# A change to a kernel

A Trainium2 kernel in raw Bass. Each change is traced through the code before it is run; then its result is given, and at the end why.

## The inputs

From the reference program:

~~~python
D_MODEL = 1024
BATCH = 1
SEQ = 2048
DEPTH = 1
DEC_BATCH = 1
DEC_SEQ = 64
PAST_LEN = 1024
CHUNK = 64
N_BRANCH = 4
W_BR = D_MODEL // 2
GMLP_CHUNK = 128
GMLP_HEADS = 4
GMLP_HD = W_BR // GMLP_HEADS
CONV_K = 31
POOL_WINDOWS = (2, 4, 8, 16)
POOL_GROUPS = len(POOL_WINDOWS)
POOL_GD = W_BR // POOL_GROUPS
POOL_STATE = max(POOL_WINDOWS) - 1
SHORT_K = 3
N_PARTS = 12
N_IN = N_PARTS * W_BR + N_BRANCH * D_MODEL
SPLITS = tuple(W_BR * i for i in range(1, N_PARTS + 1))
EPS = 1e-6
kernel_name = 'hybrid_gated_branch_streaming_step'
_drawn_inputs = setup_inputs
def setup_inputs(seed: int = 0) -> dict:
    key = jax.random.key(seed)
    ks = jax.random.split(key, 22)
    n = jax.random.normal
    f32 = jnp.float32
    return {
        'x_prompt': n(ks[0], (BATCH, SEQ, D_MODEL), f32),
        'x_sample': n(ks[1], (DEC_BATCH, DEC_SEQ, D_MODEL), f32),
        'state_conformer_conv': 0.5 * n(ks[2], (DEPTH, DEC_BATCH, CONV_K - 1, W_BR), f32),
        'state_pool': n(ks[3], (DEPTH, DEC_BATCH, POOL_STATE, W_BR), f32),
        'state_short_conv': 0.5 * n(ks[4], (DEPTH, DEC_BATCH, SHORT_K - 1, W_BR), f32),
        'g_pre': 1.0 + 0.05 * n(ks[5], (DEPTH, D_MODEL), f32),
        'g_post': 1.0 + 0.05 * n(ks[6], (DEPTH, D_MODEL), f32),
        'w_in': n(ks[7], (DEPTH, D_MODEL, N_IN), f32) * D_MODEL ** -0.5,
        'b_gate': 0.02 * n(ks[8], (DEPTH, N_BRANCH * D_MODEL), f32),
        'ln_v_g': 1.0 + 0.05 * n(ks[9], (DEPTH, W_BR), f32),
        'ln_v_b': 0.02 * n(ks[10], (DEPTH, W_BR), f32),
        'w_s': n(ks[11], (DEPTH, GMLP_HEADS, GMLP_CHUNK, GMLP_CHUNK), f32) * GMLP_CHUNK ** -0.5,
        'b_s': 1.0 + 0.1 * n(ks[12], (DEPTH, GMLP_HEADS, GMLP_CHUNK), f32),
        'conv_b_w': n(ks[13], (DEPTH, CONV_K, W_BR), f32) * CONV_K ** -0.5,
        'conv_b_bias': 0.02 * n(ks[14], (DEPTH, W_BR), f32),
        'ln_b_g': 1.0 + 0.05 * n(ks[15], (DEPTH, W_BR), f32),
        'ln_b_b': 0.02 * n(ks[16], (DEPTH, W_BR), f32),
        'pool_w': n(ks[17], (DEPTH, POOL_GROUPS, POOL_GD, POOL_GD), f32) * POOL_GD ** -0.5,
        'pool_scale': 1.0 + 0.1 * n(ks[18], (DEPTH, W_BR), f32),
        'conv_d_w': n(ks[19], (DEPTH, SHORT_K, W_BR), f32) * SHORT_K ** -0.5,
        'w_branch': n(ks[20], (DEPTH, N_BRANCH, W_BR, D_MODEL), f32) * W_BR ** -0.5,
        'w_out': n(ks[21], (DEPTH, D_MODEL, D_MODEL), f32) * D_MODEL ** -0.5,
    }
def setup_inputs(seed=0):
    import zlib
    import numpy as np
    out = dict(_drawn_inputs(seed))
    spreads = {}
    factors = {'state_short_conv': 8.768,
     'b_gate': 8.0,
     'ln_v_b': 2.725,
     'conv_b_bias': 6.788,
     'ln_b_g': 3.954,
     'ln_b_b': 23.286,
     'state_pool': 3.302,
     'pool_scale': 3.015,
     'b_s': 3.374}
    for name, (base, spread) in spreads.items():
        noise = np.random.default_rng([zlib.crc32(name.encode()), seed]).standard_normal(out[name].shape)
        drawn = base * np.exp(spread * noise) if base else spread * noise
        out[name] = __import__('jax').numpy.asarray(drawn.astype(out[name].dtype))
    for name, factor in factors.items():
        out[name] = (out[name] * factor).astype(out[name].dtype)
    return out
~~~

## The kernel

This version passes the check below. Parts that the changes do not touch are left out, as marked.

~~~python
import concourse.bass as bass
from concourse import mybir
F32 = mybir.dt.float32
F32R = mybir.dt.float32r
ALU = mybir.AluOpType
ACT = mybir.ActivationFunctionType
P = 128
DM = 1024
WB = 512
SEQ = 2048
DEC = 64
KT = DM // P
CT = WB // P
CK = 31
CH = CK - 1
PH = 15
SH = 2
EPS = 1e-6
BLK = 512
NBLK = SEQ // BLK
WMAX = BLK + DEC
RING = 4
# ... lines 23 to 26 left out
UNIT0, MAIN0 = {}, {}
_u = _m = 0
for _n, _c in SECTIONS:
    UNIT0[_n], MAIN0[_n] = _u, _m
    _u += _c
    _m += _c // 2 if _n[0] == "G" else _c
UPB, MAIN = _u, _m
NU = UPB * NBLK
SEVEN = [("D", 8), ("G1", 4), ("G2", 4), ("Z", 2), ("G3", 4)]
PAIRS = [(n, q) for n, c in SEVEN for q in range(c)]
PAIR_TILE = [MAIN0["G2b"] if (n, q) == ("G2", 3) else MAIN0[n] + 2 * q for n, q in PAIRS]
PAIR_CHUNK = [0]
for _n, _q in PAIRS:
    PAIR_CHUNK.append(PAIR_CHUNK[-1] + (9 if _n[0] == "G" else 7))
NPAIR = len(PAIRS)
NCHUNK = PAIR_CHUNK[-1]
# ... lines 43 to 48 stand in the diff
BRANCHES = [2, 0, 3, 1]
OUTBUF = [0, 1, 0, 1]
COLS = {}
_o = 0
for _n, _c in [("b_gate", 4 * KT), ("conv_w", CT * CK), ("conv_bias", CT), ("ln_g", CT), ("ln_b", CT),
               ("pool_scale", CT), ("short_w", CT * 3), ("g_pre", KT), ("g_post", KT),
# ... lines 55 to 63 left out
def side_jobs():
    first, k = {}, 0
# ... lines 66 to 69 left out
    for j in range(NBLK):
        last = j == NBLK - 1
        for name, n in [("Y", 2 if j else 0), ("P", CT), ("M", CT), ("L", 3),
                        ("H", 0 if last else 2)]:
            first[name, j + (name == "H")] = k
            k += n
    for half in range(2):
        first["Y", NBLK + half] = k
        k += 2
# ... lines 79 to 85 stand in the diff
        n = 4
        for s in shape[1:]:
            n *= s
        if addr is None:
            addr = at[0]
            at[0] += (n + 31) // 32 * 32
# ... lines 92 to 107 stand in the diff
    split_main = nc.dram_tensor("split_main", (MAIN, P, 2, DM), F32).ap()
    split_branch = nc.dram_tensor("split_branch", (4 * KT, P, 2, WB), F32).ap()
    GL = CH + BLK + CH + DEC
    glu = sb("glu", [P, CT, GL])
    cb = sb("cb", [P, CT, WMAX])
    mg_lo, mg_hi = (sb(n, [P, CT, WMAX], F32R, addr=at[0] - o) for n, o in
                    (("mg_lo", (CT * GL + CT * WMAX) * 4), ("mg_hi", CT * WMAX * 4)))
    merged_hi, merged_lo = [out_hi[0], mg_hi], [out_lo[0], mg_lo]
    EL = PH + BLK + PH + DEC + 2
    a = at[0]
    merged = sb("merged", [P, KT, WMAX])
    yT = sb("yT", [P, KT, WMAX], addr=a)
    v_smp = sb("v_smp", [P, WB], addr=a)
    a += CT * WMAX * 4
    win_a = sb("win_a", [P, EL], addr=a)
    pooled = [sb(f"pooled{b}", [P, WMAX], addr=a + EL * 4 + b * WMAX * 4) for b in range(2)]
# ... lines 124 to 129 stand in the diff
    sig = [sb(f"sig{b}", [P, WMAX]) for b in range(2)]
    zc = [sb(f"zc{b}", [P, WMAX]) for b in range(2)]
    a = at[0]
    ext = [sb(f"ext{b}", [P, EL]) for b in range(2)]
    sq_x = sb("sq_x", [P, WMAX], addr=a)
    sq_y = sb("sq_y", [P, WMAX], addr=a + EL * 4)
# ... lines 136 to 139 left out
    mean_dm = sb("mean_dm", [P, 2])
# ... lines 141 to 150 left out
    stats = sb("stats", [P, 8, 6])
    mv = sb("mv", [P, 8, 2])
    msq = sb("msq", [P, 8])
    rstd = sb("rstd", [P, 8])
# ... lines 155 to 157 left out
    part = CT * WMAX // 2 * 4
# ... lines 159 to 165 left out
    acc = nc.alloc_psum_tensor("acc", [P, 2, 2, 512], F32).ap()
    side = nc.alloc_psum_tensor("side", [P, 2, 1024], F32).ap()
    sem = nc.alloc_semaphore
    w_landed = [sem(f"w_landed{s}") for s in range(RING)]
    w_hi_done, w_lo_done = sem("w_hi_done"), sem("w_lo_done")
    first_loaded = sem("first_loaded")
    mean_set, xg_hi_done, xg_ready = sem("mean_set"), sem("xg_hi_done"), sem("xg_ready")
    pre_ready, raw_sig_ready = sem("pre_ready"), sem("raw_sig_ready")
    split_stored = [sem(f"split_stored{s}") for s in range(RING)]
    const_loaded, const_ready, halo_zeroed = sem("const_loaded"), sem("const_ready"), sem("halo_zeroed")
    acc_done = sem("acc_done")
    acc_free = [sem(f"acc_free{s}") for s in range(2)]
    side_done, side_free = sem("side_done"), sem("side_free")
    z_sig_ready, sig_used = sem("z_sig_ready"), sem("sig_used")
    cpy_used, ext_used = sem("cpy_used"), sem("ext_used")
    vn_ready, pooled_ready, sums_ready = sem("vn_ready"), sem("pooled_ready"), sem("sums_ready")
    res_ready, merge_ready = sem("res_ready"), sem("merge_ready")
    xs_ready, h_hi_done, h_ready = sem("xs_ready"), sem("h_hi_done"), sem("h_ready")
    h_odd_ready = sem("h_odd_ready")
    sq_ready, sumsq_ready, diag_ready = sem("sq_ready"), sem("sumsq_ready"), sem("diag_ready")
    msq_ready, rstd_ready = sem("msq_ready"), sem("rstd_ready")
    ln_ready, lnsig_ready = sem("ln_ready"), sem("lnsig_ready")
    x_loaded = [sem(f"x_loaded{b}") for b in range(KT // 2)]
# ... lines 189 to 194 stand in the diff
    chunk_landed = [sem(f"chunk_landed{c}") for c in range(CHUNKS)]
    chunk_done, p1_copied = sem("chunk_done"), sem("p1_copied")
    pair_summed, pair_sig, pair_used = sem("pair_summed"), sem("pair_sig"), sem("pair_used")
    states_ready, states_stored, v_stored = sem("states_ready"), sem("states_stored"), sem("v_stored")
    def width(j):
        return WMAX if j == NBLK - 1 else BLK
    def tiles(j):
        return [(0, WMAX // 2), (WMAX // 2, WMAX // 2)] if j == NBLK - 1 else [(0, BLK)]
    def n_tok(j):
        return BLK // P + (1 if j == NBLK - 1 else 0)
# ... lines 205 to 219 left out
        for t0, n, c0 in segments(j, hist):
# ... lines 221 to 229 left out
    def f(ap):
        return ap.bitcast(F32)
    TPB = BLK // P
# ... lines 233 to 239 left out
    HALF = WMAX // 2
# ... lines 241 to 254 left out
                    return (j - 1) * len(SUM_AT) + n, it - at_
        return None, None
    def unrolled(eng, j, start, end, body):
        if j:
            for i in range(start, end):
# ... lines 260 to 266 stand in the diff
    def v_tile(t):
        return side[:, t // 2, t % 2 * 512:t % 2 * 512 + WB]
    def load_x(eng, j):
        for b in range(KT // 2):
            eng.dma_start(xr[:, 2 * b:2 * b + 2, 0:width(j)],
                          x_t[:, 2 * b:2 * b + 2, j * BLK:j * BLK + width(j)]).then_inc(x_loaded[b], 16)
# ... lines 273 to 281 left out
    def _(sp):
        def raw_load(u, r, src, n):
            if not isinstance(u, int) or u >= RING:
                sp.wait_ge(w_lo_done, u - RING + 1)
            sp.dma_start(w_raw[r % RING][:, 0:n], src).then_inc(w_landed[r % RING], 16)
        def split_store(u, r, dst, n):
            sp.wait_ge(w_lo_done, u + 1)
            sp.dma_start(dst, f(w_pair[r % RING])[:, :, 0:n]).then_inc(split_stored[r % RING], 16)
        def split_load(u, r, src, n):
            sp.wait_ge(acc_done, u - RING + 1)
            sp.dma_start(f(w_pair[r % RING])[:, :, 0:n], src).then_inc(w_landed[r % RING], 16)
# ... lines 293 to 296 left out
        def split_rows(m):
            return split_main[bass.ds(m, 1), :, :, :].rearrange("o p a n -> (o p) a n")
# ... lines 299 to 302 left out
        for name, count in SECTIONS:
# ... lines 304 to 333 left out
            if name == "B":
                for dst, src in [(bs_bc[:, :, :], bs_rows.partition_broadcast(P)),
                                 (ws[:, :, :], ws_t), (tmp[:, 0:P], mask_t), (poolw[:, :, :], pool_w),
                                 (smp_g[:, :, :], st_conv), (smp_c[:, :, :], st_pool), (smp_d[:, :, :], st_short)]:
                    sp.dma_start(dst, src).then_inc(const_loaded, 16)
# ... lines 339 to 342 left out
        for r in range(4):
            sp.wait_ge(split_stored[r], 16 * (UPB // RING))
        def s_load(q):
            if q == 0:
                sp.wait_ge(w_lo_done, UPB)
            else:
                sp.wait_ge(s_stored, 32 * q)
            for t in range(2):
                sp.dma_start(w_raw[t][:, :], raw_rows(PAIR_TILE[q] + t)).then_inc(s_loaded, 16)
        def s_store(q):
            sp.wait_ge(s_lo_done, 2 * q + 2)
            for n, part in enumerate((s_hi, s_lo)):
                sp.dma_start(s_parts[q, :, n, :], f(part)).then_inc(s_stored, 16)
        def load_chunk(n, src):
            if n >= CHUNKS:
                sp.wait_ge(chunk_done, n - CHUNKS + 1)
            else:
                sp.wait_ge(acc_done, (NBLK - 1) * UPB + UNIT0["D"] - RING + n // 2 + 1)
            sp.dma_start(f(chunk[n % CHUNKS]), src).then_inc(chunk_landed[n % CHUNKS], 16)
        def load_pair(p):
# ... lines 363 to 367 left out
                srcs += [split_branch[GATED[name][0] * KT + 2 * q + t, :, :, :] for t in range(2)]
            for c, src in enumerate(srcs):
                load_chunk(PAIR_CHUNK[p] + c, src)
        def last_chunk(slot):
            return max(n for n in range(NCHUNK) if n % CHUNKS // 2 == slot)
# ... lines 373 to 385 stand in the diff
                        u = u0 + i * 4 + r
                        if phase == 0 and r == 0:
                            s_load(q)
                        if phase == 1 and r == 2:
                            s_store(q)
                        if name[0] == "G" and r % 2:
                            src, n = split_branch_rows(GATED[name][0] * KT + GATED[name][1] + i * 2 + r // 2), WB
                        elif name[0] == "G":
# ... lines 394 to 409 stand in the diff
            pool.wait_ge(w_hi_done, u + 1)
            s = r % RING
            pool.tensor_tensor(w_lo[s][:, 0:n], w_raw[s][:, 0:n], f(w_hi[s])[:, 0:n],
                               ALU.subtract).then_inc(w_lo_done, 1)
        def tick(u, r, like):
# ... lines 415 to 434 left out
        def power(n, rows=P):
            powers[0] += 1
            pool.wait_ge(msq_ready, powers[0])
            pool.tensor_tensor(rstd[0:rows, 0:n], msq[0:rows, 0:n], nhalf[0:rows, 0:n],
                               ALU.pow).then_inc(rstd_ready, 1)
# ... lines 440 to 445 left out
        def h_part(j, k):
            pool.wait_ge(h_hi_done, j * KT + k + 1)
            w = width(j)
            pool.tensor_tensor(h_lo[:, k, 0:w], xr[:, k, 0:w], f(h_hi)[:, k, 0:w], ALU.subtract).then_inc(h_ready, 1)
# ... lines 450 to 452 left out
        for j in range(NBLK):
            last = j == NBLK - 1
            for name, count in SECTIONS:
# ... lines 456 to 489 left out
                elif name == "G2":
                    each(pool, 0, n - 1, body)
                    for r in range(4):
                        tick(u0 + 4 * n - 4 + r, r, u0 + 4 * n - 4 + r)
                        if r == 1:
                            power(TPB + 1)
                else:
                    first = int(name == "G3" and not last)
                    if first:
                        body(0)
# ... lines 500 to 507 stand in the diff
            s = r % RING
            act.wait_ge(w_landed[s], (u // RING + 1) * 16 if isinstance(u, int) else u)
            act.activation(w_hi[s][:, 0:n], w_raw[s][:, 0:n], ACT.Copy).then_inc(w_hi_done, 1)
        def tick(j, u, r, like):
            if j or isinstance(u, int) and u + AHEAD >= UPB:
# ... lines 513 to 515 left out
            if not isinstance(u, int) or u >= 1:
                act.wait_ge(acc_done, u)
# ... lines 518 to 520 left out
            act.wait_ge(w_landed[s], (u - r) * (16 // RING) + ((r + AHEAD) // RING + 1) * 16)
            act.activation(w_hi[s][:, 0:n], w_raw[s][:, 0:n], ACT.Copy).then_inc(w_hi_done, 1)
        def done(u):
            act.wait_ge(acc_done, u + 1)
        def s_cast(j, it, r):
            q, phase = s_pair(j, it)
            if phase == 0 and r == 0:
                act.wait_ge(s_summed, q + 1)
                for t in range(2):
                    act.activation(s_hi[:, t * DM:(t + 1) * DM], w_raw[2 + t][:, :], ACT.Copy).then_inc(s_hi_done, 1)
        T_ORDER = (1, 2, 4, 3)
        def t_cast(n):
            act.wait_ge(t_summed, n + 1)
            act.activation(t_hi[T_ORDER[n]][:, :, :], t_sum[T_ORDER[n]][:, :, :], ACT.Copy).then_inc(t_hi_done, 1)
        def copy_p1(p):
# ... lines 536 to 539 left out
            act.wait_ge(chunk_done, PAIR_CHUNK[p] + 1)
            act.activation(c22, banks(p)[0], ACT.Copy).then_inc(p1_copied, 1)
# ... lines 542 to 547 left out
        def seven_pairs():
            for p, (name, q) in enumerate(PAIRS):
# ... lines 550 to 553 left out
                if name == "D" and q % 2:
                    act.wait_ge(pair_summed, 6 * p + 6)
                    act.activation(sig[0][:, :], zc[1][:, :], ACT.Sigmoid).then_inc(pair_sig, 1)
                elif name != "D":
                    for t in range(2):
# ... lines 559 to 561 left out
                        act.activation(sig[t][:, :], zc[t][:, :], ACT.Sigmoid, bias=bias).then_inc(pair_sig, 1)
# ... lines 563 to 565 left out
        def sigmoid(j, u, r, q, par, ready, bias=0.0):
            done(u)
            if not isinstance(q, int) or q >= 2:
                act.wait_ge(sig_used, q - 1)
            act.activation(tv(sig[par], j), accv(r % 2, j), ACT.Sigmoid, bias=bias).then_inc(ready, 1)
        def sigmoid_and_copy(j, u, r, q, par, bias=0.0):
            sigmoid(j, u, r, q, par, z_sig_ready, bias)
            act.activation(tv(zc[par], j), accv(r % 2, j), ACT.Copy).then_inc(acc_free[r % 2], 1)
        def load_xres(j):
            act.dma_start(xr[:, :, 0:width(j)], x_t[:, :, j * BLK:j * BLK + width(j)]).then_inc(xres_loaded, 16)
        def store_y(j, g):
            a, b = Y_GROUPS[g]
            act.wait_ge(y_ready, j * KT + b)
            act.dma_start(y_t[:, a:b, j * BLK:j * BLK + width(j)], xr[:, a:b, 0:width(j)]).then_inc(y_stored, 16)
        def h_part(j, k):
            act.wait_ge(xs_ready, j * KT + k + 1)
            w = width(j)
            act.activation(h_hi[:, k, 0:w], xr[:, k, 0:w], ACT.Copy).then_inc(h_hi_done, 1)
        for dst, src in [(col[:, :], cols), (ident[:, :], ident_in)]:
# ... lines 585 to 589 left out
        for k in range(KT):
            act.wait_ge(x_loaded[k // 2], 16)
            act.activation(xg_hi(k), xr[:, k, 0:BLK], ACT.Copy, scale=c1("g_pre", k)).then_inc(xg_hi_done, 1)
        hi(1, 1, DM)
        for k in range(KT):
            act.activation(merged[:, k, 0:BLK], xr[:, k, 0:BLK], ACT.Square).then_inc(sq_ready, 1)
# ... lines 596 to 602 left out
        for j in range(NBLK):
            last = j == NBLK - 1
            ub = j * UPB
            q0 = j * 64
# ... lines 607 to 630 left out
            for r in range(4):
                tick(j, u0 + r, r, u0 + r)
                done(u0 + r)
                if last and r == 3:
                    act.activation(v_smp[0:DEC, :], acc[0:DEC, 1, 0, :], ACT.Copy).then_inc(acc_free[1], 1)
                else:
                    act.drain().then_inc(acc_free[r % 2], 1)
            u0 = ub + UNIT0["C"]
            for r in range(8):
# ... lines 640 to 642 left out
                if r % 4 < 2:
# ... lines 644 to 649 left out
                    ins.then_inc(acc_free[r % 2], 1)
# ... lines 651 to 654 left out
            for r in range(8):
# ... lines 656 to 658 left out
                if r % 2 == 0:
# ... lines 660 to 662 left out
                    act.activation(tv(cpy[c % 2], j), accv(0, j), ACT.Copy).then_inc(acc_free[0], 1)
# ... lines 664 to 666 left out
                if last and r == 1:
                    act.wait_ge(vn_ready, j + 1)
                    act.dma_start(v_s, lnv_g_bc[0:DEC, :]).then_inc(v_stored, 16)
# ... lines 670 to 688 left out
            def body_d(i, par, like):
                for r in range(4):
                    u = u0 + i * 4 + r
                    tick(j, u, r, u0 + like * 4 + r)
                    if r == 0:
                        done(u)
                        act.wait_ge(cpy_used, i + (j * 8 + 4 - 1))
                        act.activation(tv(cpy[par], j), accv(0, j), ACT.Copy).then_inc(acc_free[0], 1)
# ... lines 697 to 700 left out
            if last:
                act.wait_ge(sig_used, q0 + 20)
# ... lines 703 to 711 left out
            for r in range(0 if last else 4):
                tick(j, u0 + r, r, u0 + r)
                act.wait_ge(ln_ready, j * CT + r + 1)
                act.wait_ge(sig_used, q0 + 38 + 2 * r - 1)
# ... lines 716 to 718 left out
                act.wait_ge(sig_used, q0 + 38 + 2 * r)
                act.activation(tv(sig[1], j), accv(r % 2, j), ACT.Sigmoid).then_inc(z_sig_ready, 1)
                act.activation(tv(zc[1], j), accv(r % 2, j), ACT.Copy).then_inc(acc_free[r % 2], 1)
            if not last:
                gates("G2b", 46)
# ... lines 724 to 739 stand in the diff
                                    (conv_s, smp_g), (pool_s, smp_c), (short_s, smp_d)][u - u0 - 1]
                        act.dma_start(dst, src[:, :, :]).then_inc(states_stored, 16)
                break
            for r in range(8):
                u = u0 + r
                tick(j, u, r, u)
                done(u)
                act.wait_ge(sig_used, q0 + 56 + r - 1)
                act.activation(tv(sig[r % 2], j), accv(r % 2, j), ACT.Square).then_inc(sq_ready, 1)
                act.activation(tv(yT[:, r, :], j), accv(r % 2, j), ACT.Copy,
# ... lines 750 to 768 stand in the diff
            if j == NBLK - 1:
                ins = dve.tensor_scalar(msq[0:rest, full:full + 1], side[0:rest, k % 2, full:full + 1], EPS, None,
                                        ALU.add)
            ins.then_inc(msq_ready, 1)
            msqs[0] += 1
# ... lines 774 to 780 stand in the diff
                dve.drain()
                dve.tensor_tensor(rstd_lo[:, 0:n], rstd[:, 0:n], f(rstd_hi)[:, 0:n], ALU.subtract)
                dve.drain()
                parts = [(diag_hi, f(rstd_hi)), (diag_lo, rstd_lo)]
            for dst, src in parts:
# ... lines 786 to 788 left out
        def rstd_rows(j, k, half=False, split=True):
            rstd_sum(j, k, half)
            rstd_diag(j, half, split)
        def add_square(dst, sq, w, first):
            if first:
                dve.tensor_copy(dst[:, 0:w], sq[:, 0:w])
            else:
                dve.tensor_tensor(dst[:, 0:w], dst[:, 0:w], sq[:, 0:w], ALU.add)
# ... lines 797 to 800 left out
        def y_chunk(j, m, job):
# ... lines 802 to 804 left out
            dve.tensor_tensor(xr[:, m, 0:w], xr[:, m, 0:w], yT[:, m, 0:w], ALU.add).then_inc(y_ready, 1)
        def ready_at(s, half):
            dve.wait_ge(acc_free[s], half + 1)
# ... lines 808 to 832 left out
        def w_low(u):
            dve.wait_ge(w_hi_done, u + 1)
            dve.tensor_tensor(w_lo[u][:, :], w_raw[u][:, :], f(w_hi[u]), ALU.subtract).then_inc(w_lo_done, 1)
# ... lines 836 to 842 left out
        for k in range(1, KT):
            dve.wait_ge(sq_ready, k + 1)
# ... lines 845 to 847 left out
        dve.drain().then_inc(sumsq_ready, 1)
# ... lines 849 to 854 left out
        dve.wait_ge(side_done, SIDE["H", 0] + 2)
# ... lines 856 to 864 left out
        for j in range(NBLK):
            last = j == NBLK - 1
            ub = j * UPB
# ... lines 868 to 1031 left out
            def merge(ph, start, end, conv_at=None):
# ... lines 1033 to 1035 left out
                def body(i):
                    for r in range(2):
                        m = i * 2 + r
                        half = i * 2 + (u0 // 2 + r)
# ... lines 1040 to 1233 left out
            def body_d(i, par):
# ... lines 1235 to 1239 left out
                half = u // 2 + 2 * i
# ... lines 1241 to 1258 left out
                dve.wait_ge(acc_done, u + 4 * i + 3)
                dve.tensor_tensor(tv(tmp, j), accv(0, j), tv(tmp, j), ALU.mult).then_inc(acc_free[0], 1)
# ... lines 1261 to 1267 left out
                dve.drain().then_inc(sig_used, 1)
# ... lines 1269 to 1304 left out
            else:
# ... lines 1306 to 1319 left out
                for c in range(CT):
# ... lines 1321 to 1325 left out
                    dve.drain().then_inc(sig_used, 1)
# ... lines 1327 to 1331 left out
                    dve.drain().then_inc(sig_used, 1)
# ... lines 1333 to 1335 left out
                dve.drain().then_inc(sumsq_ready, 1)
# ... lines 1337 to 1339 left out
                dve.wait_ge(side_done, SIDE["H", j + 1] + 2)
                merge(3, 2, 4)
                dve.drain().then_inc(side_free, 1)
            if last:
                dve.drain().then_inc(states_ready, 1)
# ... lines 1345 to 1394 stand in the diff
                pe.wait_ge(acc_free[s], half)
            weights_ready(j, u, slot)
            for k in range(nk):
                if per_k:
                    per_k(k)
# ... lines 1400 to 1404 left out
            ins.then_inc(acc_done, 1)
# ... lines 1406 to 1412 left out
        def full(j):
            return lambda i, u, half, r: run_unit(j, u + r, half + r // 2, r, h_hi, h_lo, KT)
        def slot_free(k):
            if not isinstance(k, int) or k >= 2:
                pe.wait_ge(side_free, k - 1)
        def sum_job(j, k, src, mean):
# ... lines 1419 to 1422 left out
            ins.then_inc(side_done, 1)
        diags = [0]
        def row_job(j, k, split=True):
# ... lines 1426 to 1428 left out
            if not split:
# ... lines 1430 to 1432 left out
                ins.then_inc(side_done, 1)
                return
            if j == NBLK - 1:
                for n, part in enumerate((diag_hi, diag_lo)):
                    pe.matmul(side[:, k % 2, BLK:WMAX], ones[0:DEC, :], part[0:DEC, TPB, 0:DEC],
                              start=(n == 0), stop=(n == 1))
            for n, part in enumerate((diag_hi, diag_lo)):
# ... lines 1440 to 1458 stand in the diff
        def square_job(j, k, src):
            sumsqs[0] += 1
            pe.wait_ge(sumsq_ready, sumsqs[0])
            sum_job(j, k, src, mean_dm[:, 0:1])
        def h_wait(j, k):
# ... lines 1464 to 1474 left out
        def early_unit(u):
            s, slot = u % 2, u % RING
            if u >= 2:
                pe.wait_ge(acc_free[s], u // 2)
# ... lines 1479 to 1489 left out
            ins.then_inc(acc_done, 1)
        for j in range(NBLK):
            last = j == NBLK - 1
            w = width(j)
            ub = j * UPB
            for r in range(8):
# ... lines 1496 to 1505 left out
                if j == 0 and r == 3:
# ... lines 1507 to 1509 left out
                    pe.matmul(side[:, k % 2, 0:CT * P], f(ones)[:, :], ws[:, :, :].rearrange("p c t -> p (c t)"),
                              start=True, stop=True).then_inc(side_done, 1)
            uv = ub + UNIT0["V"]
            pe.wait_ge(side_free, SIDE["P", j])
            for r in range(4):
# ... lines 1515 to 1521 left out
                if last:
                    if r == 0:
                        pe.wait_ge(acc_free[1], uv // 2)
# ... lines 1525 to 1527 left out
                ins.then_inc(acc_done, 1)
            def p_job(c):
# ... lines 1530 to 1537 left out
                ins.then_inc(side_done, 1)
# ... lines 1539 to 1577 left out
            def product(n, rhs, bank):
                landed(n)
                wt = chunk[n % CHUNKS]
# ... lines 1581 to 1585 left out
            def branch_unit(n, b, m):
                landed(n)
                wt = chunk[n % CHUNKS]
# ... lines 1589 to 1594 left out
                ins.then_inc(chunk_done, 1)
            def l_job(k, n):
# ... lines 1597 to 1601 left out
                ins.then_inc(side_done, 1)
            def seven_pairs():
                u0, kl = ub + UNIT0["D"], SIDE["L", j]
                skipped[0] += SEVEN_UNITS
                pe.wait_ge(side_free, kl)
                for p, (name, q) in enumerate(PAIRS):
# ... lines 1608 to 1610 left out
                    if p == 0:
                        pe.wait_ge(acc_free[0], u0 // 2)
# ... lines 1613 to 1622 left out
                    if p == 0:
                        pe.wait_ge(acc_free[1], u0 // 2)
# ... lines 1625 to 1644 left out
                    if name[0] == "G":
# ... lines 1646 to 1648 left out
                        for t in range(2):
                            pe.wait_ge(pair_used, 2 * p - 1 + t)
                            if name == "G2" and q and t == (kl + q - 1) % 2:
                                pe.wait_ge(side_free, kl + q)
# ... lines 1653 to 1659 left out
            else:
# ... lines 1661 to 1670 left out
                gated(2, 3, 4)
                gated(3, 0, 1)
                square_job(j + 1, SIDE["H", j + 1], sq_x)
                gated(3, 1, 2)
                row_job(j + 1, SIDE["H", j + 1] + 1)
# ... lines 1676 to 1711 stand in the diff
           b_gate, ln_v_g, ln_v_b, w_s, b_s, conv_b_w, conv_b_bias, ln_b_g, ln_b_b, pool_w, pool_scale,
           conv_d_w, w_branch, w_out):
    import numpy as np
    import concourse.bacc as bacc
    from concourse.bass_utils import run_bass_kernel_spmd
# ... lines 1717 to 1720 left out
    part = lambda p, c: tiles_of(w_in, p * WB + c * P)
# ... lines 1722 to 1740 left out
            ph, m0 = GATED[name]
            main += [gate(BRANCHES[ph], m0 + m) for m in range(n // 2)]
    chan = lambda a: np.asarray(a).reshape(-1, P).T
    taps = lambda a: np.asarray(a)[0].reshape(-1, CT, P).transpose(2, 1, 0)
    inv_count = np.broadcast_to(1.0 / np.arange(1, 17, dtype=np.float32), (P, 16))
# ... lines 1746 to 1758 stand in the diff
        "pool_w": np.asarray(pool_w)[0].transpose(1, 0, 2),
# ... lines 1760 to 1765 stand in the diff
    for name, a in arrays.items():
        a = np.ascontiguousarray(a)
        ins[f"in_{name}"] = a
        args.append(nc.dram_tensor(f"in_{name}", a.shape, mybir.dt.from_np(a.dtype), kind="ExternalInput").ap())
    for name, shape in _OUTS:
        args.append(nc.dram_tensor(f"out_{name}", shape, F32, kind="ExternalOutput").ap())
    build(nc, *args)
# ... lines 1773 to 1779 stand in the diff
            got["v_s"].reshape(1, 1, DEC, WB))
~~~

## The check

Each version is built for the chip and then run in the instruction-level simulator with its race detector on. The run must end, and the outputs must be finite and agree with the reference within bounds. A version can fail by a data race, a semaphore race, a deadlock, NaN or inf, wrong values, a read of memory that it has not written, or a refusal by the build. The simulator fills memory that was never written with NaN and refuses most reads of bytes that still belong to an earlier tile.

## Change 1, to the kernel above

~~~diff
--- before.py
+++ after.py
@@ -43,6 +43,8 @@
 SEVEN_UNITS = UNIT0["O"] - UNIT0["D"]
 SEVEN_SIGS = 36
 CHUNKS = 8
+TOK = 2
+N1 = WMAX - TOK * P
 TURN = (NCHUNK - 1) % CHUNKS // 2 + 1
 SUM_AT = [4, 6, 8, 10, 12, 14, 16, 18, 20, 24, 26]
 A_U, A_V, A_Z, B_A, B_B, B_Z, C_X, C_Z, D_B, D_C, D_X, D_Z = range(12)
@@ -79,7 +81,7 @@
     return first
 SIDE = side_jobs()
 def build(nc, x_t, w_main, w_branch, cols, rows, bs_rows, ws_t, mask_t, pool_w, ident_in,
-          st_conv, st_pool, st_short, y_t, conv_p, pool_p, short_p, conv_s, pool_s,
+          st_conv, st_pool, st_short, x_tok_in, y_t, y_tok, conv_p, pool_p, short_p, conv_s, pool_s,
           short_s, v_s):
     at = [0]
     def sb(name, shape, dt=F32, addr=None):
@@ -92,16 +94,20 @@
         return nc.alloc_sbuf_tensor_at(name, list(shape), dt, offset=addr).ap()
     at[0] = (nc.sbuf_base + 31) // 32 * 32
     h_hi = sb("h_hi", [P, KT, WMAX], F32R)
-    diag = sb("diag", [P, BLK // P + 1, P], addr=at[0])
+    w_far = sb("w_far", [P, RING, 2, DM], F32R, addr=at[0] - KT * WMAX * 4)
+    diag = sb("diag", [P, BLK // P + 1, P], addr=at[0] - KT * WMAX * 4 + RING * 2 * DM * 4)
     h_lo = sb("h_lo", [P, KT, WMAX], F32R)
     out_hi = [sb(f"out_hi{b}", [P, CT, WMAX], F32R) for b in range(2)]
     out_lo = [sb(f"out_lo{b}", [P, CT, WMAX], F32R) for b in range(2)]
     raw_at = at[0]
     w_raw = [sb(f"w_raw{s}", [P, DM]) for s in range(RING)]
+    g_tok = sb("g_tok", [P, DM], addr=raw_at)
+    y_g = sb("y_g", [P, TOK, DM], addr=raw_at + DM * 4)
     s_hi = sb("s_hi", [P, 2 * DM], F32R, addr=raw_at)
     s_lo = sb("s_lo", [P, 2 * DM], F32R, addr=raw_at + 2 * DM * 4)
     pair_at = at[0]
     w_pair = [sb(f"w_pair{s}", [P, 2, DM], F32R) for s in range(RING)]
+    w_near = sb("w_near", [P, RING, 2, DM], F32R, addr=pair_at)
     w_hi, w_lo = [w[:, 0, :] for w in w_pair], [w[:, 1, :] for w in w_pair]
     chunk = [sb(f"chunk{c}", [P, 2, WB], F32R, addr=pair_at + c * 2 * WB * 4) for c in range(CHUNKS)]
     s_parts = nc.dram_tensor("s_parts", (NPAIR, P, 2, 4 * WB), F32).ap()
@@ -124,6 +130,8 @@
     a = at[0]
     xr = sb("xr", [P, KT, WMAX])
     xr_at = a
+    x_end = sb("x_end", [P, KT, N1], addr=a)
+    x_tok = sb("x_tok", [P, TOK, DM], addr=a + KT * N1 * 4)
     cpy = [sb(f"cpy{b}", [P, WMAX], addr=a + b * WMAX * 4) for b in range(2)]
     win_b = sb("win_b", [P, EL], addr=a + 2 * WMAX * 4)
     v_n = sb("v_n", [P, BLK // P + 1, WB], addr=a + KT * WMAX * 4 - (BLK // P + 1) * WB * 4)
@@ -189,6 +197,8 @@
     xres_loaded, y_ready, y_stored = sem("xres_loaded"), sem("y_ready"), sem("y_stored")
     lnv_loaded = sem("lnv_loaded")
     ln_used = sem("ln_used")
+    far_landed = [sem(f"far_landed{s}") for s in range(RING)]
+    tok_ready, tok_stored = sem("tok_ready"), sem("tok_stored")
     s_loaded, s_summed, s_hi_done = sem("s_loaded"), sem("s_summed"), sem("s_hi_done")
     s_lo_done, s_stored = sem("s_lo_done"), sem("s_stored")
     t_summed, t_hi_done, t_lo_done = sem("t_summed"), sem("t_hi_done"), sem("t_lo_done")
@@ -260,7 +270,8 @@
                 body(i)
         else:
             each(eng, start, end, body)
-    HALF_TILES = [(0, P), (P, P), (2 * P, HALF - 2 * P)]
+    END_TILES = [(0, P), (P, P), (2 * P, N1 - 2 * P)]
+    assert 0 < N1 - 2 * P <= P
     def h_count(j, k):
         return k // 2 if j == 0 else KT // 2 + (j - 1) * KT + k
     Y_GROUPS = [(0, CT), (CT, KT)]
@@ -373,13 +384,14 @@
         for j in range(1, NBLK):
             for name, count in SECTIONS:
                 u0 = j * UPB + UNIT0[name]
+                if j == NBLK - 1 and name == "O":
+                    break
                 if j == NBLK - 1 and UNIT0["D"] <= UNIT0[name] < UNIT0["O"]:
                     if name == "D":
                         sp.wait_ge(s_stored, 32 * NPAIR)
                         for p in range(NPAIR):
                             load_pair(p)
                     continue
-                turn = TURN if j == NBLK - 1 and name == "O" else 0
                 def body(i):
                     q, phase = s_pair(j, UNIT0[name] // 4 + i)
                     for r in range(4):
@@ -394,16 +406,22 @@
                             src, n = split_rows(MAIN0[name] + i * 2 + r // 2), DM
                         else:
                             src, n = split_rows(MAIN0[name] + i * 4 + r), DM
-                        if j == NBLK - 1 and i == 0 and name == "O":
-                            slot = (r + turn) % RING
-                            sp.wait_ge(chunk_done, last_chunk(slot) + 1)
-                            sp.dma_start(f(w_pair[slot])[:, :, 0:n], src).then_inc(w_landed[slot], 16)
-                        else:
-                            split_load(u, r + turn, src, n)
+                        split_load(u, r, src, n)
                 for i in range(count // 4):
                     body(i)
-        for r in range(KT):
-            split_load(NU + r, r + TURN, split_rows(MAIN0["O"] + r), DM)
+        for m in (0, 1, 4, 2, 5, 3, 6, 7):
+            if m < RING:
+                slot = (m + TURN) % RING
+                sp.wait_ge(chunk_done, last_chunk(slot) + 1)
+                sp.dma_start(f(w_near)[:, slot, :, :], split_rows(MAIN0["O"] + m)).then_inc(w_landed[slot], 16)
+            else:
+                sp.wait_ge(chunk_done, PAIR_CHUNK[NPAIR - 1] + 6)
+                sp.dma_start(f(w_far)[:, m - RING, :, :], split_rows(MAIN0["O"] + m)).then_inc(far_landed[m - RING], 16)
+        for t in range(TOK):
+            for hf in range(2):
+                sp.wait_ge(tok_ready, 2 * t + hf + 1)
+                sp.dma_start(y_tok[:, t, hf * WB:(hf + 1) * WB], y_g[:, t, hf * WB:(hf + 1) * WB]).then_inc(tok_stored, 16)
+        sp.wait_ge(tok_stored, 32 * TOK)
     @blk.gpsimd
     def _(pool):
         def lo(u, r, n, first=False):
@@ -500,8 +518,9 @@
                         power(TPB + 1)
                     each(pool, first, n - 1, body)
                     body(n - 1, n - 1)
-        for half in range(2):
-            power(len(HALF_TILES))
+        power(len(END_TILES))
+        for t in range(TOK):
+            power(1)
     @blk.scalar
     def _(act):
         def hi(u, r, n, first=False):
@@ -724,16 +743,18 @@
                 gates("G3", 48)
             u0 = ub + UNIT0["O"]
             if last:
-                for u in range(u0, u0 + 2 * KT):
-                    half, m = (u - u0) // KT, (u - u0) % KT
+                for u in range(u0, u0 + KT):
+                    m = u - u0
                     done(u)
-                    act.wait_ge(sig_used, q0 + 56 + u - u0 - 1)
-                    act.activation(sig[m % 2][:, 0:HALF], acc[:, m % 2, half, 0:HALF], ACT.Square).then_inc(sq_ready, 1)
-                    act.activation(yT[:, m, half * HALF:(half + 1) * HALF], acc[:, m % 2, half, 0:HALF], ACT.Copy,
+                    act.wait_ge(sig_used, q0 + 56 + m - 1)
+                    act.activation(sig[m % 2][:, 0:N1], acc[:, m % 2, 0, 0:N1], ACT.Square).then_inc(sq_ready, 1)
+                    act.activation(yT[:, m, 0:N1], acc[:, m % 2, 0, 0:N1], ACT.Copy,
                                    scale=c1("g_post", m)).then_inc(acc_free[m % 2], 1)
                     if u == u0:
                         act.wait_ge(v_stored, 16)
-                        load_xres(j)
+                        act.dma_start(x_end[:, :, :], x_t[:, :, j * BLK + TOK * P:SEQ + DEC]).then_inc(xres_loaded, 16)
+                        act.dma_start(x_tok[:, :, :], x_tok_in).then_inc(xres_loaded, 16)
+                        act.dma_start(g_tok[:, :], rows[2 * WB:2 * WB + DM].partition_broadcast(P)).then_inc(xres_loaded, 16)
                         act.wait_ge(states_ready, 1)
                     elif u <= u0 + 6:
                         dst, src = [(conv_p, halo_g), (pool_p, halo_c), (short_p, halo_d),
@@ -750,19 +771,17 @@
                                scale=c1("g_post", r)).then_inc(acc_free[r % 2], 1)
                 h_part(j + 1, r)
         j = NBLK - 1
-        act.wait_ge(y_ready, j * KT + KT // 2)
-        act.dma_start(y_t[:, :, j * BLK:j * BLK + HALF], xr[:, :, 0:HALF]).then_inc(y_stored, 16)
-        for m in range(0, KT, 2):
-            act.wait_ge(y_ready, j * KT + KT // 2 + m // 2 + 1)
-            act.dma_start(y_t[:, m:m + 2, j * BLK + HALF:j * BLK + WMAX],
-                          xr[:, m:m + 2, HALF:WMAX]).then_inc(y_stored, 16)
+        for g in range(2):
+            act.wait_ge(y_ready, j * KT + KT // 4 * (g + 1))
+            act.dma_start(y_t[:, g * CT:(g + 1) * CT, j * BLK:j * BLK + N1],
+                          x_end[:, g * CT:(g + 1) * CT, :]).then_inc(y_stored, 16)
         act.wait_ge(states_stored, 16 * 6)
-        act.wait_ge(y_stored, 16 * (len(Y_GROUPS) * (NBLK - 1) + 1 + KT // 2))
+        act.wait_ge(y_stored, 16 * (len(Y_GROUPS) * (NBLK - 1) + 2))
     @blk.vector
     def _(dve):
         msqs = [0]
         def rstd_sum(j, k, half=False):
-            full, rest = (2, HALF - 2 * P) if half else (TPB, DEC)
+            full, rest = (2, N1 - 2 * P) if half else (TPB, DEC)
             dve.wait_ge(side_done, k + 1)
             dve.drain()
             ins = dve.tensor_scalar(msq[:, 0:full], side[:, k % 2, 0:full], EPS, None, ALU.add)
@@ -774,7 +793,7 @@
             dve.drain().then_inc(side_free, 1)
         def rstd_diag(j, half=False, split=True):
             dve.wait_ge(rstd_ready, msqs[0])
-            n = len(HALF_TILES) if half else n_tok(j)
+            n = len(END_TILES) if half else n_tok(j)
             parts = [(diag, rstd)]
             if split and not half:
                 dve.tensor_copy(rstd_hi[:, 0:n], rstd[:, 0:n])
@@ -1345,50 +1364,60 @@
             for m in range(KT):
                 dve.wait_ge(sq_ready, KT * (j + 1) + m + 1)
                 dve.drain()
-                add_square(sq_y, sig[m % 2], HALF if last else w, m == 0)
+                add_square(sq_y, sig[m % 2], N1 if last else w, m == 0)
                 dve.drain().then_inc(sig_used, 1)
             dve.drain().then_inc(sumsq_ready, 1)
-        def y_pair(half, m, job):
-            t0, t1 = half * HALF, (half + 1) * HALF
-            dve.tensor_tensor(yT[:, m:m + 2, t0:t1], yT[:, m:m + 2, t0:t1],
-                              side[:, job % 2, 0:HALF].unsqueeze(1).to_broadcast([P, 2, HALF]), ALU.mult)
+        def y_pair(m, job):
+            dve.tensor_tensor(yT[:, m:m + 2, 0:N1], yT[:, m:m + 2, 0:N1],
+                              side[:, job % 2, 0:N1].unsqueeze(1).to_broadcast([P, 2, N1]), ALU.mult)
             dve.drain()
-            dve.tensor_tensor(xr[:, m:m + 2, t0:t1], xr[:, m:m + 2, t0:t1], yT[:, m:m + 2, t0:t1],
+            dve.tensor_tensor(x_end[:, m:m + 2, :], x_end[:, m:m + 2, :], yT[:, m:m + 2, 0:N1],
                               ALU.add).then_inc(y_ready, 1)
+        def tok_half(t, hf):
+            dve.wait_ge(acc_done, NU + 2 * t + hf + 1)
+            dve.bn_stats(stats[:, 2 * t + hf, :], acc[:, t, hf, :])
+            if hf:
+                dve.drain()
+                dve.bn_aggr(mv[:, t, :], stats[:, 2 * t:2 * t + 2, :])
+                dve.drain()
+                dve.scalar_tensor_tensor(msq[:, 0:1], mv[:, t, 0:1], mv[:, t, 0:1], mv[:, t, 1:2], ALU.mult, ALU.add)
+                dve.drain()
+                dve.tensor_scalar(msq[:, 0:1], msq[:, 0:1], EPS, None, ALU.add).then_inc(msq_ready, 1)
+                msqs[0] += 1
+            dve.tensor_tensor(y_g[:, t, hf * WB:(hf + 1) * WB], acc[:, t, hf, :], g_tok[:, hf * WB:(hf + 1) * WB],
+                              ALU.mult)
+        def tok_end(t):
+            dve.wait_ge(rstd_ready, msqs[0])
+            dve.drain()
+            for hf in range(2):
+                s = slice(hf * WB, (hf + 1) * WB)
+                dve.scalar_tensor_tensor(y_g[:, t, s], y_g[:, t, s], rstd[:, 0:1], x_tok[:, t, s],
+                                         ALU.mult, ALU.add).then_inc(tok_ready, 1)
         j = NBLK - 1
         k = SIDE["Y", NBLK]
-        for m in range(KT):
-            dve.wait_ge(sq_ready, KT * (NBLK + 1) + m + 1)
-            dve.drain()
-            add_square(sq_y[:, HALF:WMAX], sig[m % 2], HALF, m == 0)
-            dve.drain().then_inc(sig_used, 1)
-            if m == 0:
-                rstd_rows(j, k, half=True)
-            if m == 2:
-                dve.wait_ge(xres_loaded, 16 * NBLK)
-                dve.wait_ge(side_done, k + 2)
-                for s in range(2):
-                    dve.wait_ge(acc_free[s], NU // 2)
-            if 2 <= m < 6:
-                y_pair(0, 2 * (m - 2), k + 1)
-        dve.drain().then_inc(sumsq_ready, 1)
-        dve.drain().then_inc(side_free, 1)
-        k = SIDE["Y", NBLK + 1]
         rstd_rows(j, k, half=True)
+        dve.wait_ge(xres_loaded, 16 * (NBLK + 2))
         for s in range(2):
-            dve.wait_ge(acc_free[s], (NU + KT) // 2)
+            dve.wait_ge(acc_free[s], NU // 2)
+        tok_half(0, 0)
         dve.wait_ge(side_done, k + 2)
-        for m in range(0, KT, 2):
-            y_pair(1, m, k + 1)
+        y_pair(0, k + 1)
+        y_pair(2, k + 1)
+        tok_half(0, 1)
+        y_pair(4, k + 1)
+        tok_end(0)
+        y_pair(6, k + 1)
+        tok_half(1, 0)
+        tok_half(1, 1)
+        tok_end(1)
     @blk.tensor
     def _(pe):
         skipped = [0]
-        def weights_ready(j, u, slot, place=None):
+        def weights_ready(j, u, slot):
             if j == 0:
                 pe.wait_ge(w_lo_done, u + 1)
             else:
-                first = u - (slot if place is None else place) - skipped[0]
-                pe.wait_ge(w_landed[slot], first * (16 // RING) + 16)
+                pe.wait_ge(w_landed[slot], (u - slot - skipped[0]) * (16 // RING) + 16)
         def run_unit(j, u, half, r, rhs_hi, rhs_lo, nk, per_k=None):
             s, slot = r % 2, r % RING
             if not isinstance(half, int) or half >= 1:
@@ -1440,19 +1469,18 @@
                 ins = pe.matmul(side[:, k % 2, 0:BLK], ones[:, :], part[:, 0:TPB, :].rearrange("p t n -> p (t n)"),
                                 start=(n == 0), stop=(n == 1))
             ins.then_inc(side_done, 1)
-        def half_sum_job(k, half):
+        def end_sum_job(k):
             sumsqs[0] += 1
             pe.wait_ge(sumsq_ready, sumsqs[0])
             slot_free(k)
-            for t, (t0, n) in enumerate(HALF_TILES):
-                ins = pe.matmul(side[0:n, k % 2, t:t + 1], sq_y[:, half * HALF + t0:half * HALF + t0 + n],
-                                mean_dm[:, 0:1], start=True, stop=True)
+            for t, (t0, n) in enumerate(END_TILES):
+                ins = pe.matmul(side[0:n, k % 2, t:t + 1], sq_y[:, t0:t0 + n], mean_dm[:, 0:1], start=True, stop=True)
             ins.then_inc(side_done, 1)
-        def half_row_job(k):
+        def end_row_job(k):
             slot_free(k)
             diags[0] += 1
             pe.wait_ge(diag_ready, diags[0])
-            for t, (t0, n) in enumerate(HALF_TILES):
+            for t, (t0, n) in enumerate(END_TILES):
                 ins = pe.matmul(side[:, k % 2, t0:t0 + n], f(ones)[0:n, :], diag[0:n, t, 0:n], start=True, stop=True)
             ins.then_inc(side_done, 1)
         sumsqs = [0]
@@ -1676,36 +1704,46 @@
                 gated(3, 2, 4)
             def rhs_k(parts, k):
                 return parts[k // CT][:, k % CT, :]
-            def out_unit(u, m, bands):
-                s, slot = m % 2, (m + TURN if last else m) % RING
+            def out_unit(u, m):
+                s, slot = m % 2, m % RING
                 pe.wait_ge(acc_free[s], u // 2)
-                weights_ready(j, u, slot, m % RING)
+                if not last:
+                    weights_ready(j, u, slot)
+                    w_pairs, t0, n = w_pair[slot], 0, w
+                elif m < RING:
+                    slot = (m + TURN) % RING
+                    pe.wait_ge(w_landed[slot], (u - m - skipped[0]) * (16 // RING) + 16)
+                    w_pairs, t0, n = w_near[:, slot, :, :], TOK * P, N1
+                else:
+                    pe.wait_ge(far_landed[slot], 16)
+                    w_pairs, t0, n = w_far[:, slot, :, :], TOK * P, N1
                 for k in range(KT):
-                    if u == ub + UNIT0["O"]:
+                    if m == 0:
                         pe.wait_ge(merge_ready, j * KT + k + 1)
-                    for n, (wt, parts) in enumerate([(w_hi, merged_hi), (w_hi, merged_lo), (w_lo, merged_hi)]):
-                        for b, (t0, mm) in bands:
-                            ins = pe.matmul(acc[:, s, b, 0:mm], wt[slot][:, k * P:(k + 1) * P],
-                                            rhs_k(parts, k)[:, t0:t0 + mm],
-                                            start=(k == 0 and n == 0), stop=(k == KT - 1 and n == 2))
+                    for c, (part, parts) in enumerate([(0, merged_hi), (0, merged_lo), (1, merged_hi)]):
+                        ins = pe.matmul(acc[:, s, 0, 0:n], w_pairs[:, part, k * P:(k + 1) * P],
+                                        rhs_k(parts, k)[:, t0:t0 + n],
+                                        start=(k == 0 and c == 0), stop=(k == KT - 1 and c == 2))
                 ins.then_inc(acc_done, 1)
-            bands = list(enumerate(tiles(j)))
-            if not last:
-                for m in range(KT):
-                    out_unit(ub + UNIT0["O"] + m, m, bands)
-            else:
-                for m in range(KT):
-                    out_unit(ub + UNIT0["O"] + m, m, bands[0:1])
-                for m in range(KT):
-                    out_unit(NU + m, m, bands[1:2])
-                    if m == 0:
-                        half_sum_job(SIDE["Y", NBLK], 0)
-                    if m == 2:
-                        half_row_job(SIDE["Y", NBLK] + 1)
-        half_sum_job(SIDE["Y", NBLK + 1], 1)
-        half_row_job(SIDE["Y", NBLK + 1] + 1)
+            def tok_tile(t, jobs=()):
+                jobs = dict(jobs)
+                pe.wait_ge(acc_free[t], NU // 2)
+                for hf, ws_ in enumerate((w_near, w_far)):
+                    for k in range(KT):
+                        if (hf, k) in jobs:
+                            jobs[hf, k]()
+                        for c, (part, parts) in enumerate([(0, merged_hi), (0, merged_lo), (1, merged_hi)]):
+                            ins = pe.matmul(acc[:, t, hf, :], rhs_k(parts, k)[:, t * P:(t + 1) * P],
+                                            ws_[:, :, part, k * P:(k + 1) * P],
+                                            start=(k == 0 and c == 0), stop=(k == KT - 1 and c == 2))
+                    ins.then_inc(acc_done, 1)
+            for m in range(KT):
+                out_unit(ub + UNIT0["O"] + m, m)
+        k0 = SIDE["Y", NBLK]
+        tok_tile(0, {(0, 4): lambda: end_sum_job(k0), (1, 4): lambda: end_row_job(k0 + 1)})
+        tok_tile(1)
     block.__exit__(None, None, None)
-_OUTS = [("y_t", (P, KT, SEQ + DEC)), ("conv_p", (P, CT, CH)), ("pool_p", (P, CT, PH)),
+_OUTS = [("y_t", (P, KT, SEQ + DEC - TOK * P)), ("y_tok", (P, TOK, DM)), ("conv_p", (P, CT, CH)), ("pool_p", (P, CT, PH)),
          ("short_p", (P, CT, SH)), ("conv_s", (P, CT, CH)), ("pool_s", (P, CT, PH)), ("short_s", (P, CT, SH)),
          ("v_s", (DEC, WB))]
 def kernel(x_prompt, x_sample, state_conformer_conv, state_pool, state_short_conv, g_pre, g_post, w_in,
@@ -1746,13 +1784,16 @@
     cols = np.concatenate([chan(b_gate), taps(conv_b_w).reshape(P, -1), chan(conv_b_bias), chan(ln_b_g),
                            chan(ln_b_b), chan(pool_scale), taps(conv_d_w).reshape(P, -1), chan(g_pre),
                            chan(g_post), inv_count, chan(ln_v_g), chan(ln_v_b)], axis=1)
+    tok0 = (NBLK - 1) * BLK
+    turned = [(s - TURN) % RING for s in range(RING)] + list(range(RING, KT))
     arrays = {
         "x_t": np.concatenate([np.asarray(x_prompt)[0], np.asarray(x_sample)[0]]).T.reshape(KT, P, -1)
                  .transpose(1, 0, 2),
         "w_main": np.stack(main),
         "w_branch": np.stack([tiles_of(w_br[b], m * P) for b in BRANCHES for m in range(KT)]),
         "cols": cols,
-        "rows": np.concatenate([np.asarray(a).reshape(-1) for a in (ln_v_g, ln_v_b)]),
+        "rows": np.concatenate([np.asarray(a).reshape(-1) for a in (ln_v_g, ln_v_b)]
+                               + [np.asarray(g_post).reshape(KT, P)[turned].reshape(-1)]),
         "bs_rows": np.asarray(b_s)[0],
         "ws_t": np.asarray(w_s)[0].transpose(2, 0, 1),
         "mask_t": np.triu(np.ones((P, P), np.float32)),
@@ -1760,6 +1801,8 @@
         "ident": np.eye(P, dtype=np.float32),
         "st_conv": taps(state_conformer_conv[0]), "st_pool": taps(state_pool[0]),
         "st_short": taps(state_short_conv[0]),
+        "x_tok": np.asarray(x_prompt)[0][tok0:tok0 + TOK * P].reshape(TOK, P, KT, P)[:, :, turned].transpose(1, 0, 2, 3)
+                   .reshape(P, TOK, DM),
     }
     nc = bacc.Bacc("TRN2", target_bir_lowering=False, num_devices=1)
     ins, args = {}, []
@@ -1773,7 +1816,10 @@
     r = run_bass_kernel_spmd(nc, [ins], core_ids=[0]).results[0]
     got = {name: r[f"out_{name}"] for name, _ in _OUTS}
     rows_back = lambda a: a.transpose(2, 1, 0).reshape(1, 1, a.shape[2], WB)
-    y = got["y_t"].transpose(2, 1, 0).reshape(1, SEQ + DEC, DM)
+    y_end = np.empty((TOK, P, KT, P), np.float32)
+    y_end[:, :, turned] = got["y_tok"].reshape(P, TOK, KT, P).transpose(1, 0, 2, 3)
+    y = got["y_t"].transpose(2, 1, 0).reshape(-1, DM)
+    y = np.concatenate([y[:tok0], y_end.reshape(-1, DM), y[tok0:]]).reshape(1, SEQ + DEC, DM)
     return (y[:, :SEQ], y[:, SEQ:],
             rows_back(got["conv_p"]), rows_back(got["pool_p"]), rows_back(got["short_p"]),
             rows_back(got["conv_s"]), rows_back(got["pool_s"]), rows_back(got["short_s"]),
~~~

### Trace

1. Hunks in order.
- TOK = 2, N1 = 576 − 256 = 320.
- `build` gains `x_tok_in`, `y_tok`.
- `w_far` aliases h_hi onward. `diag` moves to h_hi + 32768.
- `g_tok`, `y_g` alias w_raw. `w_near` aliases w_pair.
- `x_end`, `x_tok` alias xr.
- New semaphores `far_landed`, `tok_ready`, `tok_stored`.
- END_TILES = (0,128), (128,128), (256,64).
- SP: last-block "O" loads replaced by eight resident loads; `y_tok` stores.
- Pool: closing `power` calls 2 → 3.
- ACT: last "O" loop has 8 units of width 320, three loads on `xres_loaded`, two y stores.
- DVE: `rstd_sum` widths, `y_pair`, `tok_half`, `tok_end`.
- PE: `weights_ready`, end jobs, `out_unit`, `tok_tile`.
- Host: output shapes, `turned` permutation.

2. Byte layout. `sb` advances `at[0]` inside the h_hi call, so `at[0] - KT*WMAX*4` is h_hi's start H; h_hi is 18432 bytes. `w_far` is 4·2·1024·4 = 32768 bytes: all of h_hi and 14336 bytes of h_lo. `diag` takes H+32768..H+35328, inside h_lo (ends H+36864), clear of `w_far`. `g_tok` 4096 plus `y_g` 8192 fits w_raw's 16384. `x_end` 10240 plus `x_tok` 8192 is 18432, exactly xr. Nothing grows.

3. `diag` is still inside h_lo, as before at its start. It now covers h_lo bytes 14336..16896, rows k = 6 (13824..16128) and 7, rather than k = 0 and 1. Does a `diag` write or read now meet h_lo rows 6, 7? Later rows are written later, by `h_part` on Pool or, for odd rows in block 0, by `h_odd` on DVE, which wait on `h_hi_done` j·KT+k+1, so writes after diag reads are ordered at least as late as rows 0, 1. Reads of h_lo by PE in `run_unit` finish together at `acc_done`; the last block's products raise `chunk_done`. The lines using `diag` in earlier blocks (786–788, 1430–1432) are left out.

4. `w_far` load against readers of h. SP waits `chunk_done >= PAIR_CHUNK[NPAIR-1] + 6`. The last pair is G3 with 9 chunks: seven products then two `branch_unit` chunks, which use branch outputs. Six chunks done means products 0..5 of the last pair are complete; product 6 (chunk index +6) may still run. Does product 6 read the h region? Its rhs is one of the seven Strassen operands: `T_ORDER = (1, 2, 4, 3)` are summed operands `t_hi`/`t_sum`, and the others are raw quarters of h. The deliberate figure 6 suggests the seventh product uses a summed operand, but where `t_hi`/`t_lo` live (lines 159–165) and the product order (1608–1644) are left out. This place stays open.

5. `w_near` loads. m = 0..3 wait `chunk_done >= last_chunk(slot)+1`, the same guard the removed branch used. NCHUNK = 8·7 + 4·9 + 4·9 + 2·7 + 4·9 = 178; 177 % 8 = 1, TURN = 1. m = 0 goes to slot 1, last chunk 171; m = 3 to slot 0, last chunk 177. PE waits `w_landed[slot] >= (u - m - skipped)·4 + 16`, equal to the old formula with place = m. For m ≥ 4, `far_landed[m % 4] >= 16`, one DMA each. SP order 0,1,4,2,5,3,6,7 waits only on `chunk_done`, which PE raises before "O"; no cycle.

6. `out_unit` for earlier blocks: `acc[:, s, 0, 0:512]`, one band as before, `w_pair[slot][:, part, ...]` equals w_hi/w_lo. `m == 0` matches the old test.

7. Matmul in `tok_tile`: out `acc[:, t, hf, :]` is one bank, 512 fp32. Stationary is merged [128 channels, 128 tokens], F32R. Moving is `ws_[:, :, part, k*P:(k+1)*P]`, shape [128, 4, 128], F32R, 512 elements; partitions come from dim 0 only, later steps are 2048 elements inside the row. Column group s of hf = 0 is slot s, holding m = (s − 1) % 4, which is `turned[s]`. `g_tok`, `x_tok` and the host unpermute use the same `turned`. Values agree. All eight weights were waited for in the earlier units.

8. PSUM guards. `tok_tile(t)` waits `acc_free[t] >= NU//2`; units m = 6, 7 bring `acc_free[0]`, `[1]` to NU/2 by ACT's last copy. Bank hf = 1 was last used in the seven pairs, before `merge_ready`. `acc_done`: skipped units, whether counted, are as in the old numbering where `done(u)` and NU were consistent; tile halves give NU+1..NU+4, matching `NU + 2t + hf + 1`. DVE reads bank (0,0) while PE writes (0,1): different banks.

9. Deadlock check. PE: `end_sum_job(k0)` needs `sumsq_ready`, from DVE after ACT's eight squares, which need the out units that PE issues before `tok_tile(0)`. DVE `rstd_rows` needs `side_done k+1`; gets it mid half (0,0). `tok_half(0,0)` needs `acc_done NU+1`; PE reaches it before `end_row_job`, which waits on `diag_ready`, raised earlier inside `rstd_rows`. No cycle. `xres_loaded`: 3 earlier loads plus 3 new is 96 = 16·(4+2), the full sum. `y_ready`: 24 + 2 and 24 + 4 after pairs (0,2) and (4,6). `y_stored`: 6 + 2 stores.

10. DVE neighbours in `tok_half(0,1)`: `bn_stats` writes slot 1, drain, `bn_aggr` reads slots 0, 1, drain, msq, drain. mean² + var gives the mean square over 1024. `msq` was read by Pool's `power(3)`, which DVE awaited in `rstd_diag`. Pool's `power(1)` writes `rstd` after `msq_ready`, behind the drains that follow the diag reads. `tok_end(0)` waits `rstd_ready`, drains, then reads `y_g`.

11. Second tile. `tok_end(0)` reads `rstd[:,0:1]`; the next Pool write follows `msq_ready` from `tok_half(1,1)`, raised after drains. `msq` rewrite follows the `rstd_ready` wait of `tok_end(0)`. In `y_pair`, a drain separates the write and read of yT. `y_pair(2)` touches other rows than `y_pair(0)`.

12. Pool count: `power(3)`, `power(1)`, `power(1)` against `msq_ready` increments from `rstd_sum`, `tok_half(0,1)`, `tok_half(1,1)`. Three and three. Pool-to-Pool write of `rstd` is ordered through DVE's wait.

13. `g_tok` DMA into w_raw[0] and `y_g` writes. SP waited `s_stored 32·NPAIR` before the pair chunks, PE waited for those chunks, and ACT issues after `done(u0)`. The chain orders it. `x_end`/`x_tok` loads sit where `load_xres` stood, same bytes, same waits. ACT squares and `add_square` use width 320. `rstd_sum` rest 64 matches END_TILES.

14. `diag` in the last job: DVE writes H+32768 onward, disjoint from `w_far` that PE reads in `tok_tile`. `y_t` writes columns 1536..1856 of 1856; every output column is written. `tok_ready` 1..4 each from one instruction in order; `tok_stored` 64 = 32·2.

15. Forecast. No printed line gives a fault. The riskiest new access is the `w_far` DMA over h_hi and h_lo, guarded by `sp.wait_ge(chunk_done, PAIR_CHUNK[NPAIR - 1] + 6)`; whether the seventh product reads h lies in omitted lines. The moved `diag` comes second. On the printed lines the version is expected to pass, with a data race the likeliest alternative.

Verdict before the run: it passes the check (chance of passing: 62 in 100).

### Result

The version passed the check. It also gave the right result on a Trainium2 chip.

## Why change 1 passed

A near version read memory that it had not written, or went out of bounds:

~~~text
RuntimeError: Attempt to read data for sbuf tensor w_near_69 (id: 26) accessed memory that's potentially conflicting with
  - w_pair0_65 (line 94, 
~~~

From that version to this one:

~~~diff
--- before.py
+++ after.py
@@ -414,5 +414,5 @@
                 slot = (m + TURN) % RING
                 sp.wait_ge(chunk_done, last_chunk(slot) + 1)
-                sp.dma_start(f(w_pair[slot]), split_rows(MAIN0["O"] + m)).then_inc(w_landed[slot], 16)
+                sp.dma_start(f(w_near)[:, slot, :, :], split_rows(MAIN0["O"] + m)).then_inc(w_landed[slot], 16)
             else:
                 sp.wait_ge(chunk_done, PAIR_CHUNK[NPAIR - 1] + 6)
@@ -1714,5 +1714,5 @@
                     slot = (m + TURN) % RING
                     pe.wait_ge(w_landed[slot], (u - m - skipped[0]) * (16 // RING) + 16)
-                    w_pairs, t0, n = w_pair[slot], TOK * P, N1
+                    w_pairs, t0, n = w_near[:, slot, :, :], TOK * P, N1
                 else:
                     pe.wait_ge(far_landed[slot], 16)
~~~

The most fragile new access is the moving operand of `tok_tile`, `ws_[:, :, part, k * P:(k + 1) * P]` with `ws_` being `w_near`. It reads all four ring slots in one access pattern, over bytes that also carry the names `w_pair0..3` and `chunk`. The rule comes from the simulator's check: most reads of bytes that still belong to an earlier tile are refused.

This version writes those bytes under the name that reads them: `sp.dma_start(f(w_near)[:, slot, :, :], split_rows(MAIN0["O"] + m))` fills slots 1, 2, 3, 0 for m = 0..3. The guard before it is `sp.wait_ge(chunk_done, last_chunk(slot) + 1)`, and PE waits on `w_landed[slot]` in `out_unit`.

The near version loaded through `f(w_pair[slot])` and read `w_pair[slot]` in `out_unit`. `w_near` was then never written under its own name, and its only remaining reader, `tok_tile`, met bytes owned by `w_pair0`. The message names exactly that pair: a read of `w_near_69` conflicting with `w_pair0_65`. `w_pair0` is slot 0 of `w_near`, at the same addresses (`addr=pair_at`), so on the chip the near version would likely have read the right weights (not run). In the passing kernel before the change, `out_unit` read these bytes through `w_hi` and `w_lo`, views of `w_pair`, the name that loaded them.

The trace in hindsight. The counts hold: NCHUNK 178, TURN 1, last chunks 171 and 177, `diag` at H+32768..H+35328, `xres_loaded` 96. Steps 5, 7, 9 and 13 carried the forecast.

The trace never asked under which name `w_near` was written, which is the line the near version broke; step 5 checked only its slots and semaphores. Step 15 ranked the `w_far` load as the riskiest access instead.

Steps 3, 4, 8 and 13 rested on left-out lines, and step 4 guessed the seventh product's operand. The pass settles steps 3 and 4 for the simulator: no race was reported for the `w_far` load or the moved `diag`.

To carry over. When a change adds a wider alias over existing SBUF buffers so that one operand can span them, check that the load before the first read writes through that same alias. Otherwise the simulator refuses most such reads as belonging to the older tensor.
